# A change to a kernel

A Trainium2 kernel in Tile. Each change is traced through the code before it is run; then its result is given, and at the end why.

## The inputs

From the reference program:

~~~python
D_MODEL = 1024
BATCH = 1
SEQ = 2048
DEPTH = 1
DEC_BATCH = 1
DEC_SEQ = 256
PAST_LEN = 128
D_PLE = 256
CHUNK = 64
N_DIR = 2
EPS = 1e-6
GLA_HEADS = 4
GLA_KEY = D_MODEL // 2
GLA_VAL = D_MODEL
GLA_DK = GLA_KEY // GLA_HEADS
GLA_DV = GLA_VAL // GLA_HEADS
GLA_RANK = 16
GLA_TAU = 16.0
SSD_WIDTH = D_MODEL
SSD_HEADDIM = 64
SSD_HEADS = SSD_WIDTH // SSD_HEADDIM
SSD_GROUPS = 4
SSD_HPG = SSD_HEADS // SSD_GROUPS
SSD_STATE = 128
SSD_CONV = 5
SSD_XBC = SSD_WIDTH + 2 * SSD_GROUPS * SSD_STATE
MIX_WIDTH = GLA_VAL + SSD_WIDTH
SPLIT_SIZES = (GLA_KEY, GLA_KEY, GLA_VAL, GLA_VAL, N_DIR * GLA_RANK,
               SSD_WIDTH, SSD_XBC, N_DIR * SSD_HEADS)
IN_WIDTH = (2 * GLA_KEY + 2 * GLA_VAL + N_DIR * GLA_RANK
            + SSD_WIDTH + SSD_XBC + N_DIR * SSD_HEADS)
kernel_name = "hybrid_gla_ssd_parallel_encoder"
_drawn_inputs = setup_inputs
def setup_inputs(seed: int = 0) -> dict:
    key = jax.random.key(seed)
    ks = jax.random.split(key, 24)
    nrm = jax.random.normal
    f32 = jnp.float32
    dt0 = jnp.exp(jax.random.uniform(ks[12], (DEPTH, N_DIR, SSD_HEADS), f32,
                                     float(np.log(1e-3)), float(np.log(1e-1))))
    return {
        "x_prompt": nrm(ks[0], (BATCH, SEQ, D_MODEL), f32),
        "x_sample": nrm(ks[1], (DEC_BATCH, DEC_SEQ, D_MODEL), f32),
        "p_prompt": nrm(ks[2], (DEPTH, BATCH, SEQ, D_PLE), f32),
        "p_sample": nrm(ks[3], (DEPTH, DEC_BATCH, DEC_SEQ, D_PLE), f32),
        "norm_g": 1.0 + 0.02 * nrm(ks[4], (DEPTH, D_MODEL), f32),
        "w_in": nrm(ks[5], (DEPTH, D_MODEL, IN_WIDTH), f32) * D_MODEL ** -0.5,
        "w_gla_gate": nrm(ks[6], (DEPTH, N_DIR, GLA_RANK, GLA_KEY), f32) * GLA_RANK ** -0.5,
        "b_gla_gate": 0.1 * nrm(ks[7], (DEPTH, N_DIR, GLA_KEY), f32),
        "gla_onorm_g": 1.0 + 0.02 * nrm(ks[8], (DEPTH, GLA_DV), f32),
        "conv_w": nrm(ks[9], (DEPTH, SSD_CONV, SSD_XBC), f32) * SSD_CONV ** -0.5,
        "conv_b": 0.02 * nrm(ks[10], (DEPTH, SSD_XBC), f32),
        "dt_bias": dt0 + jnp.log(-jnp.expm1(-dt0)),
        "a_log": jnp.log(jax.random.uniform(ks[11], (DEPTH, N_DIR, SSD_HEADS), f32, 1.0, 16.0)),
        "d_skip": 1.0 + 0.1 * nrm(ks[13], (DEPTH, SSD_HEADS), f32),
        "ssd_norm_g": 1.0 + 0.02 * nrm(ks[14], (DEPTH, SSD_WIDTH), f32),
        "w_out": nrm(ks[15], (DEPTH, MIX_WIDTH, D_MODEL), f32) * MIX_WIDTH ** -0.5,
        "w_ple_gate": nrm(ks[16], (DEPTH, D_MODEL, D_MODEL), f32) * D_MODEL ** -0.5,
        "w_ple_proj": nrm(ks[17], (DEPTH, D_PLE, D_MODEL), f32) * D_PLE ** -0.5,
        "ple_norm_g": 1.0 + 0.02 * nrm(ks[18], (DEPTH, D_MODEL), f32),
        "final_norm_g": 1.0 + 0.02 * nrm(ks[19], (D_MODEL,), f32),
    }
def setup_inputs(seed=0):
    import zlib
    import numpy as np
    out = dict(_drawn_inputs(seed))
    spreads = {}
    factors = {'norm_g': 2.942,
     'b_gla_gate': 4.23,
     'gla_onorm_g': 23.759,
     'conv_b': 20.976,
     'ssd_norm_g': 42.888,
     'ple_norm_g': 200.0,
     'final_norm_g': 22.763,
     'd_skip': 63.655}
    for name, (base, spread) in spreads.items():
        noise = np.random.default_rng([zlib.crc32(name.encode()), seed]).standard_normal(out[name].shape)
        drawn = base * np.exp(spread * noise) if base else spread * noise
        out[name] = __import__('jax').numpy.asarray(drawn.astype(out[name].dtype))
    for name, factor in factors.items():
        out[name] = (out[name] * factor).astype(out[name].dtype)
    return out
~~~

## The kernel

This version passes the check below. Parts that the changes do not touch are left out, as marked.

~~~python
import math
from contextlib import ExitStack
import concourse.bass as bass
import concourse.tile as tile
from concourse import mybir
from concourse._compat import with_exitstack
F32 = mybir.dt.float32
F32R = mybir.dt.float32r
AF = mybir.ActivationFunctionType
ALU = mybir.AluOpType
PSUM = bass.MemoryType.PSUM
DRAM = bass.MemoryType.DRAM
P = 128
T = 256
C = 128
NBP, NBS = 8, 1
# ... lines 17 to 22 stand in the diff
QS = 128 ** -0.5
CLAMP = -40.0 * TAU
@with_exitstack
def hybrid(ctx, tc, xT, pT, wsec, wsmall, wlast, wproj, wgate, bgate, norm_g, gla_g,
           conv_w, conv_b, dt_bias, a_log, d_skip, ssd_g, ple_g, fin_g, levels, out):
    nc = tc.nc
    ve, sc, po, te, sy = nc.vector, nc.scalar, nc.gpsimd, nc.tensor, nc.sync
    const = ctx.enter_context(tc.tile_pool(name="const", bufs=1))
    dram = ctx.enter_context(tc.tile_pool(name="scratch", bufs=1, space=DRAM))
    wpool = ctx.enter_context(tc.tile_pool(name="wpool", bufs=1))
    upool = ctx.enter_context(tc.tile_pool(name="upool", bufs=1))
    pp = ctx.enter_context(tc.tile_pool(name="pp", bufs=1, space=PSUM))
    banks = {"pj": 4, "p1": 3, "p2": 1}
    def bank(tag, shape, name):
        return pp.tile(shape, F32, name=name, tag=tag, bufs=banks[tag])
    uD = [dram.tile([P, KT, T], F32, name=f"uD{b}") for b in range(NB)]
    lrD = [dram.tile([96, T], F32, name=f"lrD{b}") for b in range(NB)]
    fbD = [dram.tile([32, T], F32, name=f"fbD{b}") for b in range(NB)]
    tmD = [dram.tile([P, 4, 48], F32, name=f"tmD{b}") for b in range(NB)]
    ebD = [dram.tile([32, T], F32, name=f"ebD{b}") for b in range(NB)]
    mixD = [dram.tile([8, P, 2, T], F32, name=f"mixD{b}") for b in range(NB)]
    ssD = [dram.tile([8, 1, T], F32, name=f"ssD{b}") for b in range(NB)]
    rD = [dram.tile([NH, T], F32, name=f"rD{b}") for b in range(NB)]
    zD = [dram.tile([P, 2, T], F32, name=f"zD{b}") for b in range(NB)]
    UD = [[dram.tile([P, 2, T], F32, name=f"UD{b}_{q}") for q in range(2)] for b in range(NB)]
    SbD = [dram.tile([2, P, T], F32, name=f"SbD{b}") for b in range(NB)]
    hD = [dram.tile([P, KT, T], F32, name=f"hD{b}") for b in range(NB)]
    h1D = [dram.tile([P, KT, T], F32, name=f"h1D{b}") for b in range(NB)]
    ident = const.tile([P, P], F32, name="ident")
    po.memset(ident, 0.0)
    po.affine_select(out=ident, in_=ident, compare_op=ALU.not_equal, fill=1.0, base=0,
# ... lines 54 to 56 left out
    po.memset(mask, 1.0)
    ve.tensor_copy(one, mask[:, 0, 0:1])
    ones = one.to_broadcast([P, P])
    po.memset(mask, 0.0)
    po.affine_select(out=mask[:, 0, :], in_=mask[:, 0, :], compare_op=ALU.is_gt, fill=1.0, base=0,
                     pattern=[[-1, C]], channel_multiplier=1)
    po.affine_select(out=mask[:, 1, :], in_=mask[:, 1, :], compare_op=ALU.is_ge, fill=1.0, base=0,
# ... lines 64 to 89 left out
    dtb = vec("dtb", dt_bias, [32, 1])
# ... lines 91 to 96 left out
    po.affine_select(out=dirm[:, 0:1], in_=dirm[:, 0:1], compare_op=ALU.is_ge, fill=0.0, base=15,
                     pattern=[[0, 1]], channel_multiplier=-1)
    po.affine_select(out=dirm[:, 1:2], in_=dirm[:, 1:2], compare_op=ALU.is_ge, fill=0.0, base=-16,
                     pattern=[[0, 1]], channel_multiplier=1)
# ... lines 101 to 111 left out
            raw = upool.tile([P, 4, T], F32, name=f"wr_{tag}_{kh}", tag="uraw", bufs=2)
            sy.dma_start(raw, src[kh])
            hi, lo = (wpool.tile([P, 4, T], F32R, name=f"w{q}_{tag}_{kh}", tag=f"w{q}", bufs=8) for q in "hl")
# ... lines 115 to 120 left out
    def load_u(src, name, hi_eng):
        u = new_u(name)
        for kh in range(2):
            raw = upool.tile([P, 4, T], F32, name=f"{name}_r{kh}", tag="uraw", bufs=2)
            sy.dma_start(raw, src[:, 4 * kh:4 * kh + 4, :])
            split(raw, u[kh][0], u[kh][1], hi_eng, po)
        return u
# ... lines 128 to 137 left out
    def total(ps, x, tag, name, hi_eng, lo_eng):
        hl = tmp(tag, [P, 2, T], name, F32R)
        hi, lo = hl[:, 0, :], hl[:, 1, :]
        split(x, hi, lo, hi_eng, lo_eng)
        te.matmul(ps, lhsT=ones, rhs=hi, start=True, stop=False)
        te.matmul(ps, lhsT=ones, rhs=lo, start=False, stop=True)
# ... lines 144 to 151 left out
    def proj_f(w, u, name):
        ps = bank("pj", [P, 2, T], name)
        mm3_bank(ps, lambda f: wcols(w, f), lambda f: ucols(u))
        return ps
    def proj_t(w, u, name):
        ps = bank("pj", [P, 2, T], name)
# ... lines 158 to 160 left out
        sc.activation(r, ss, AF.Ln, bias=e[:, 0:1], scale=1.0 / n)
        sc.activation(r, r, AF.Exp, scale=-0.5)
    def seq_edges(b):
        return b in (0, NBP), b in (NBP - 1, NB - 1)
    with ExitStack() as mctx:
        mp = mctx.enter_context(tc.tile_pool(name="mix", bufs=1))
        bufs = {"t4k": 2, "dk": 6, "tm": 2, "zo": 4, "eb": 2, "mx": 7, "q1": 3, "lr": 2, "y1": 10, "qd": 10, "ac": 12,
                "Us": 1, "Ul": 2, "S1": 2, "S2": 2, "xr": 2, "xc": 2, "ad": 3, "wg": 1, "tot": 3, "hl": 1}
        def tmp(tag, shape, name, dt=F32):
            return mp.tile(shape, dt, name=name, tag=tag, bufs=bufs[tag])
# ... lines 171 to 173 left out
        for q in ("h", "l"):
            wsm.append(tmp("mx", [P, KT, 64], f"wsm_{q}", F32R))
        split(raw, wsm[0], wsm[1], ve, ve)
        def prep_load(b):
            if b % 2 == 0:
                xs = [tmp("xr", [P, 4, T], f"p{b}x{kh}") for kh in range(2)]
                for kh in range(2):
                    sy.dma_start(xs[kh], xT[b][:, 4 * kh:4 * kh + 4, :])
                return [xs[n // 2][:, 2 * (n % 2):2 * (n % 2) + 2, :] for n in range(4)]
            xs = [tmp("zo", [P, 2, T], f"p{b}x{n}") for n in range(4)]
# ... lines 184 to 190 stand in the diff
                sq = tmp("t4k", [P, 2, 2, T], f"{nm}sq{kh}")
                for n in range(2):
                    sc.activation(sq[:, n], xs[2 * kh + n], AF.Square)
                eng.tensor_tensor(sq[:, 0], sq[:, 0], sq[:, 1], ALU.add)
# ... lines 195 to 202 stand in the diff
            u = new_u(nm + "u")
            for n, x in enumerate(xs):
                for f in range(2):
                    ve.scalar_tensor_tensor(x[:, f, :], x[:, f, :], g_in[:, 2 * n + f:2 * n + f + 1], r, ALU.mult,
                                            ALU.mult)
                sy.dma_start(uD[b][:, 2 * n:2 * n + 2, :], x)
                k = slice(2 * (n % 2), 2 * (n % 2) + 2)
                split(x, u[n // 2][0][:, k], u[n // 2][1][:, k], sc, (ve, po)[n // 2])
            return u
        def prep_small(b, u):
            nm = f"g{b}"
            ps = bank("pj", [64, T], nm + "ps")
            mm3(ps, lambda k: (wsm[0][:, k, :], wsm[1][:, k, :]), ucols(u))
            lr = tmp("lr", [96, T], nm + "lr", F32R)
            sc.activation(lr[32:64], ps[32:64], AF.Copy)
# ... lines 218 to 229 stand in the diff
            ve.scalar_tensor_tensor(ed, xd, 0.0, ed, ALU.max, ALU.add)
            st = tmp("q1", [96, T], nm + "st")
            po.tensor_copy(st[32:64], ed)
            ad = xd
            ve.tensor_scalar(ad, ed, aneg[:, 0:1], None, ALU.mult)
            for c in range(2):
                cs = slice(c * C, (c + 1) * C)
                ve.tensor_tensor_scan(fw[:, cs], ad[:, cs], zero[0:32], 0.0, ALU.add, ALU.add)
                rev = lambda t: bass.AP(t.tensor, t[:, c * C + C - 1:c * C + C].offset, [list(t.ap[0]), [-1, C]])
                ve.tensor_tensor_scan(rev(tl), rev(ad), zero[0:32], 0.0, ALU.add, ALU.add)
            ve.tensor_scalar(tl, tl, dirm[:, 1:2], None, ALU.mult)
            ve.scalar_tensor_tensor(st[0:32], fw, dirm[:, 0:1], tl, ALU.mult, ALU.add)
            sy.dma_start(fbD[b], st[0:32])
            for c in range(2):
                cs = slice(c * C, (c + 1) * C)
                sc.activation(tl[:, cs], st[0:32, cs], AF.Exp, scale=-1.0, bias=fw[:, c * C + C - 1:c * C + C])
            ve.tensor_tensor(st[64:96], tl, ed, ALU.mult)
            ex = fw
            sc.activation(ex, st[0:32], AF.Exp)
            sy.dma_start(ebD[b], ex)
            pt = bank("p2", [P, 2, 96], nm + "pt")
            for c in range(2):
                te.transpose(pt[:, c, :], st[:, c * C:(c + 1) * C], ident[0:96, 0:96])
            tm = tmp("q1", [P, 4, 48], nm + "tm")
            for c in range(2):
# ... lines 255 to 266 stand in the diff
        def chunks(d):
            return (0, 1) if d == 0 else (1, 0)
        def fresh(d, b, c):
            first, last = seq_edges(b)
            return (first and c == 0) if d == 0 else (last and c == 1)
# ... lines 272 to 276 left out
        def state_step(s, d, b, c, a, U, nm, eng):
            old = None if fresh(d, b, c) else s.S[d]
            S = tmp("S1" if d == s.d1 else "S2", [P, T], nm)
            if old is None:
                copy(eng, S, U)
            elif s.kind == "g":
                ve.scalar_tensor_tensor(S, old, a, U, ALU.mult, ALU.add)
            else:
                eng.tensor_tensor(S.rearrange("p (r e) -> p r e", e=64), old.rearrange("p (r e) -> p r e", e=64),
                                  a.unsqueeze(2).to_broadcast([P, 4, 64]), ALU.mult)
                eng.tensor_tensor(S, S, U, ALU.add)
            s.S[d] = S
        def chunk_sums(cm, la, bound, op):
            for c in range(2):
                cs = slice(c * C, (c + 1) * C)
                ve.tensor_tensor_scan(cm[:, 0, cs], la[:, 0, cs], bound, 0.0, ALU.add, op)
                rev = lambda t: bass.AP(t.tensor, t[:, 1, c * C + C - 1:c * C + C].offset, [list(t.ap[0]), [-1, C]])
                ve.tensor_tensor_scan(rev(cm), rev(la), bound, 0.0, ALU.add, op)
        def gate_weights(h, nm):
            raw = tmp("q1", [96, 2, P], nm + "wgr")
            po.memset(raw, 0.0)
# ... lines 298 to 300 left out
            wg = tmp("wg", [96, 2, P], nm + "wg", F32R)
            ve.tensor_copy(wg, raw)
            ve.tensor_tensor(wg[64:96], raw[64:96], wg[64:96].bitcast(F32), ALU.subtract)
            return wg
        def load_lr(b, nm):
            lr = tmp("lr", [96, T], nm, F32R)
            sy.dma_start(lr.bitcast(F32), lrD[b])
            return lr
        def log_decay(nm, wg, lr, bias):
            pg = bank("pj", [P, 2, T], nm + "pg")
            e = tmp("dk", [P, 2, T], nm + "e")
            m = tmp("dk", [P, 2, T], nm + "m")
            for d in range(2):
                te.matmul(pg[:, d, :], lhsT=wg[:, d, :], rhs=lr, start=True, stop=True)
                sc.activation(e[:, d, :], pg[:, d, :], AF.Abs, bias=bias[:, d:d + 1])
                ve.tensor_scalar(m[:, d, :], pg[:, d, :], bias[:, d:d + 1], 0.0, ALU.add, ALU.min)
            sc.activation(e, e, AF.Exp, scale=-1.0)
            sc.activation(e, e, AF.Ln, bias=1.0)
            po.tensor_tensor(m, m, e, ALU.subtract)
            return m, e
        def gla_decay(s, b, wg, lr):
            nm = f"s{s.i}b{b}d"
            m, e = log_decay(nm, wg, lr, bg[:, s.h])
            cm = e
            chunk_sums(cm, m, floor, ALU.max)
            ve.tensor_tensor(fmin, fmin, cm[:, 0, C - 1::C], ALU.min)
            ve.tensor_tensor(fmin, fmin, cm[:, 1, 0::C], ALU.min)
            E = tmp("dk", [P, 2, T], nm + "E")
            sc.activation(E, cm, AF.Exp, scale=1.0 / TAU)
            sc.activation(m, cm, AF.Exp, scale=-1.0 / TAU)
            s.E[b] = (E, m)
        def gla_qk(s, b, pq):
            nm = f"s{s.i}b{b}q"
            d1, d2 = s.d1, 1 - s.d1
            storage(s, b)
            E, En = s.E[b]
            q1 = tmp("q1", [P, T], nm + "q1")
            qt = {d1: q1, d2: s.qd[b]}
# ... lines 339 to 347 left out
            for c in range(2):
                ve.tensor_copy(s.ac[b][:, c, 0:1], acol(d2, c))
                ve.tensor_copy(s.ac[b][:, c, 1:2], acol(d1, c))
            s.E[b] = (qt, q1, kt, kh)
        def gla_first(s, b, v):
            d1, d2 = s.d1, 1 - s.d1
            nm = f"s{s.i}b{b}f"
            qt, q1, kt, kh = s.E.pop(b)
            pa = bank("p1", [P, 2, 2, C], nm + "pa")
            for c in range(2):
                for d in range(2):
                    cs = slice(c * C, (c + 1) * C)
                    te.matmul(pa[:, c, d, :], lhsT=kt[:, d, cs], rhs=qt[d][:, cs], start=True, stop=True,
                              skip_group_check=True)
            am = tmp("mx", [P, 2, 2, C], nm + "am")
            ve.tensor_tensor(am, pa, mask.unsqueeze(1).to_broadcast([P, 2, 2, C]), ALU.mult)
            att = am[:, :, 0, :]
            po.tensor_tensor(att, am[:, :, 0, :], am[:, :, 1, :], ALU.add)
            pt = bank("p1", [P, 2, 2, C], nm + "pt")
            for d in range(2):
                for c in range(2):
# ... lines 369 to 374 stand in the diff
                cs = slice(c * C, (c + 1) * C)
                pu = bank("p1", [P, 2, T], f"{nm}pu{c}")
                for d in (d1, d2):
                    te.matmul(pu[:, d, :], lhsT=kT[:, d, c, :], rhs=v[:, c, :], start=True, stop=True,
                              skip_group_check=True)
                inter = not fresh(d1, b, c)
                for f in range(2):
                    te.matmul(py[:, c, f, :], lhsT=v[:, c, f * P:(f + 1) * P], rhs=att[:, c, :], start=True,
                              stop=not inter, skip_group_check=True)
                    if inter:
                        te.matmul(py[:, c, f, :], lhsT=s.S[d1][:, f * P:(f + 1) * P], rhs=q1[:, cs], start=False,
                                  stop=True, skip_group_check=True)
                state_step(s, d1, b, c, s.ac[b][:, c, 1:2], pu[:, d1, :], f"{nm}S{c}", ve)
# ... lines 388 to 393 stand in the diff
            xr, js = s.xr[b], slice(2 * j, 2 * j + 2)
            sc.activation(xr[:, js, 2:T + 2], ps, AF.Copy)
            first, last = seq_edges(b)
            if first:
                po.memset(xr[:, js, 0:2], 0.0)
            if last:
                po.memset(xr[:, js, T + 2:T + 4], 0.0)
# ... lines 401 to 406 left out
        def ssd_conv(s, b, j):
# ... lines 408 to 414 left out
            for f, t in enumerate(tiles):
                x = xr[:, 2 * j + f]
                sc.activation(cc[:, f, :], x[:, 0:T], AF.Identity, scale=cw[:, t, 0:1], bias=cb[:, t:t + 1])
                sc.activation(c4[:, f, :], x[:, 4:T + 4], AF.Copy, scale=cw[:, t, 4:5])
            for f, t in enumerate(tiles):
                for k in range(1, 4):
                    ve.scalar_tensor_tensor(cc[:, f, :], xr[:, 2 * j + f, k:k + T], cw[:, t, k:k + 1], cc[:, f, :],
                                            ALU.mult, ALU.add)
            po.tensor_tensor(cc, cc, c4, ALU.add)
            th = c4
            sc.activation(th, cc, AF.Tanh)
            if j == 0:
                xc = s.xc[b] = tmp("xc", [P, 3, T], nm + "xc")
                ve.scalar_tensor_tensor(xc[:, 0:2], th, 1.0, cc, ALU.add, ALU.mult)
                y1 = s.y1[b].rearrange("p c f i -> p f c i")
                for f in range(2):
                    ve.tensor_scalar(y1[:, f], xc[:, f, :].rearrange("p (c i) -> p c i", c=2),
                                     dsk[:, 2 * g + f:2 * g + f + 1], None, ALU.mult)
            else:
# ... lines 434 to 440 stand in the diff
            for hh in range(2):
                sy.dma_start(t[64 * hh:64 * hh + 64],
                             bass.AP(src.tensor, src.offset + (16 * d + 4 * g + hh) * T, [[0, 64], [2 * T, 2], [1, T]]))
            return t
        def ssd_first(s, b, xc):
            d1, d2, g = s.d1, 1 - s.d1, s.h
            nm = f"s{s.i}b{b}f"
            Bf, Cf = xc[:, 2, :], s.qd[b]
            pb = bank("p1", [P, 2, 2, C], nm + "pb")
            pcb, pbt = pb[:, 0], pb[:, 1]
            pxt = bank("p1", [P, 2, 2, C], nm + "pxt")
            for c in range(2):
                cs = slice(c * C, (c + 1) * C)
                te.matmul(pcb[:, c, :], lhsT=Bf[:, cs], rhs=Cf[:, cs], start=True, stop=True, skip_group_check=True)
            for c in range(2):
                cs = slice(c * C, (c + 1) * C)
                for f in range(2):
                    te.transpose(pxt[:, c, f, :], xc[:, f, cs], ident)
# ... lines 459 to 462 left out
            xt = tmp("mx", [P, 2, T], nm + "xt")
            sc.activation(xt, pxt.rearrange("p c f e -> p c (f e)"), AF.Copy)
            tm = tmp("tm", [P, 2, 3, 2, 4], nm + "tm")
            sy.dma_start(tm.rearrange("p c k d r -> p (c k d r)"), tmD[b][:, g, :])
            xh = []
            for d in range(2):
                t = tmp("mx", [P, 2, T], f"{nm}xh{d}")
# ... lines 470 to 473 left out
                xh.append(t)
            bt = tmp("q1", [P, 2, C], nm + "bt")
            sc.activation(bt, pbt, AF.Copy)
            src = fbD[b]
            ad = tmp("ad", [P, 2, 2, 4], nm + "ad")
            Gs = {}
            for c in chunks(s.d1):
                fb = tmp("t4k", [P, 2, 4, C], f"{nm}fb{c}")
# ... lines 482 to 484 left out
                sc.activation(ad[:, 0, c, :], fb[:, 0, :, C - 1], AF.Exp)
                sc.activation(ad[:, 1, c, :], fb[:, 1, :, 0], AF.Exp)
# ... lines 487 to 489 left out
                po.tensor_tensor(sg, sg, cum, ALU.subtract)
# ... lines 491 to 494 left out
                G = tmp("mx", [P, 4, C], f"{nm}G{c}")
                for r in range(4):
                    sc.activation(G[:, r, :], cbm[:, c, 1, :], AF.Copy, scale=col(1, 1, r))
                    ve.scalar_tensor_tensor(G[:, r, :], cbm[:, c, 0, :], col(1, 0, r), G[:, r, :], ALU.mult, ALU.add)
# ... lines 499 to 504 stand in the diff
                pi = bank("p1", [P, 2, 2, C], nm + "pi")
                e1 = ebc(d1, g, b, nm + "e1")
            U = tmp("Us", [P, 2, T], nm + "U")
            for c in chunks(d1):
                cs = slice(c * C, (c + 1) * C)
                pu = bank("p1", [P, 2, T], f"{nm}pu{c}")
                for d in (d1, d2):
                    te.matmul(pu[:, d, :], lhsT=bt[:, c, :], rhs=xh[d][:, c, :], start=True, stop=True,
                              skip_group_check=True)
                for r in range(4):
                    te.matmul(py[64 * (r % 2):64 * (r % 2) + 64, c, r // 2, :], lhsT=xt[:, c, 64 * r:64 * r + 64],
                              rhs=Gs[c][:, r, :], start=True, stop=True, skip_group_check=True)
                if not fresh(d1, b, c):
                    for f in range(2):
                        te.matmul(pi[:, c, f, :], lhsT=s.S[d1][:, f * P:(f + 1) * P], rhs=Cf[:, cs], start=True,
                                  stop=True, skip_group_check=True)
# ... lines 521 to 526 stand in the diff
                    t = e1.rearrange("p f (c i) -> p c f i", c=2)[:, c]
                    ve.tensor_tensor(t, pi[:, c], t, ALU.mult)
# ... lines 529 to 539 stand in the diff
            o = tmp("zo", [P, 2, T], nm + "o")
            ov = o.rearrange("p f (c i) -> p c f i", c=2)
            y1 = s.y1.pop(b)
            for c in chunks(d2):
                cs = slice(c * C, (c + 1) * C)
                if not fresh(d2, b, c):
                    for f in range(2):
                        te.matmul(pf[:, c, f, :], lhsT=s.S[d2][:, f * P:(f + 1) * P], rhs=s.qd[b][:, cs], start=True,
                                  stop=True, skip_group_check=True)
                a = s.ac[b][:, c, 0:1] if s.kind == "g" else s.ac[b][:, c, :]
                if fresh(d2, b, c):
                    s.S[d2] = U[:, c, :]
                else:
                    state_step(s, d2, b, c, a, U[:, c, :], f"{nm}S{c}", po)
                if fresh(d2, b, c):
                    po.tensor_copy(ov[:, c], y1[:, c])
                elif s.kind == "g":
                    ve.tensor_tensor(ov[:, c], pf[:, c], y1[:, c], ALU.add)
                else:
# ... lines 559 to 565 stand in the diff
            sc.activation(o, o if kind == "g" else w, AF.Square)
# ... lines 567 to 575 stand in the diff
            ve.scalar_tensor_tensor(zz, zz, 1.0, pz, ALU.add, ALU.mult)
            return zz
        def rows(dst, src):
            for h in range(dst.shape[1]):
                sy.dma_start(dst[:, h, :], bass.AP(src.tensor, src.offset + h * T, [[0, P], [1, T]]))
        def mix_block(b, half, r, name):
            u = new_u(name)
            for kh in range(2):
                raw = upool.tile([P, 4, T], F32, name=f"{name}_r{kh}", tag="uraw", bufs=2)
# ... lines 585 to 590 left out
                split(raw, u[kh][0], u[kh][1], sc, po)
            return u
        def gla_mix(b, nm):
            rc = tmp("lr", [NH, T], nm + "rc")
            sy.dma_start(rc, ssD[b][0:NH, 0])
            rstd(rc, rc, 256.0, eps[0:NH])
            sy.dma_start(rD[b], rc)
            r = [tmp("zo", [P, 2, T], f"{nm}r{j}") for j in range(2)]
            for j in range(2):
# ... lines 600 to 606 stand in the diff
            return pairs[n]
# ... lines 608 to 614 stand in the diff
            prev, nxt = secs[i - 1] if i else None, secs[i + 1] if i < 7 else None
# ... lines 616 to 666 stand in the diff
                        wg = gate_weights(nxt.h, f"s{i + 1}")
                elif n == NB // 2:
                    wo.append(load_w(wlast[0], "oa0"))
                if last and s.kind == "s" and nxt is not None:
                    lrs = [load_lr(b2, f"s{i + 1}b{b2}lr") for b2 in nxt.order[:2]]
# ... lines 672 to 678 stand in the diff
            ve.tensor_tensor(att, pa, ident, ALU.mult)
            B = C // 2
            for l in range(7):
                n = C // (2 * B)
                ex = tmp("q1", [P, 2, C], f"{nm}ex{l}")
# ... lines 684 to 694 left out
                pa = bank("p1", [P, C], f"{nm}pa{l}")
                te.matmul(pa, lhsT=ex[:, 1], rhs=ex[:, 0], start=True, stop=True)
                am = tmp("q1", [P, C], f"{nm}am{l}")
                ve.tensor_tensor(am, pa, lv[:, l, :], ALU.mult)
                ve.tensor_tensor(att, att, am, ALU.add)
                B //= 2
        def gla_exact(h):
            nm = "x"
            w = {}
            for n, key in enumerate(("qk", "v", "z")):
                w[key] = []
                for kh in range(2):
                    t = (tmp("xr", [P, 4, T], f"{nm}w{key}{kh}") if n == 0 else
                         upool.tile([P, 4, T], F32, name=f"{nm}w{key}{kh}", tag="uraw" if n == 1 else "uh",
                                    bufs=n + 1))
                    sy.dma_start(t, wsec[6 * h + n, kh])
                    w[key].append(t)
            lv = tmp("t4k", [P, 7, C], nm + "lv")
            sy.dma_start(lv, levels)
            wg = gate_weights(h, nm)
            bias = tmp("tot", [P, 2], nm + "bias")
            sy.dma_start(bias, bgate[h])
            def load(b, tag):
                u = [upool.tile([P, 4, T], F32, name=f"{nm}{tag}{b}{kh}", tag="ul", bufs=3) for kh in range(2)]
                for kh in range(2):
                    sy.dma_start(u[kh], uD[b][:, 4 * kh:4 * kh + 4, :])
# ... lines 721 to 725 left out
            def kv(b, u, tag):
                ps = bank("pj", [P, 2, T], f"{nm}{tag}pk{b}")
# ... lines 728 to 741 left out
            def update(b, c, d, cm, k, v, S, tag):
# ... lines 743 to 752 left out
                kT = tmp("q1", [P, C], n + "kT")
# ... lines 754 to 757 left out
                ve.scalar_tensor_tensor(S2, S, tot[:, 1:2], pu, ALU.mult, ALU.add)
                return S2
            def state0(n):
                S = tmp("S1", [P, T], n)
                ve.memset(S, 0.0)
                return S
            for b in range(NB - 1, -1, -1):
                u = load(b, "a")
                pk, v = kv(b, u, "a")
                k = tmp("q1", [P, T], f"{nm}ak{b}")
                sc.activation(k, pk[:, 1, :], AF.Copy)
                cm = decays(b, "a")
                for c in (1, 0):
                    if fresh(1, b, c):
                        S = state0(f"{nm}aS0{b}")
                    sy.dma_start(SbD[b][c], S)
                    S = update(b, c, 1, cm, k, v, S, "a")
            for b in range(NB):
# ... lines 776 to 778 left out
                pz = bank("pj", [P, 2, T], f"{nm}pz{b}")
                for f in range(2):
                    px_f(pz[:, f, :], "z", f, u)
                zz = gate_z(pz, f"{nm}z{b}", "zo")
                qk = tmp("mx", [P, 2, T], f"{nm}qk{b}")
                sc.activation(qk[:, 0, :], pq[:, 0, :], AF.Copy, scale=QS)
                sc.activation(qk[:, 1, :], pq[:, 1, :], AF.Copy)
# ... lines 786 to 791 left out
                for c in range(2):
                    cs = slice(c * C, (c + 1) * C)
                    if fresh(0, b, c):
                        S = state0(f"{nm}bS0{b}")
                    Sb = tmp("Ul", [P, T], f"{nm}Sb{b}{c}")
                    sy.dma_start(Sb, SbD[b][c])
                    att = tmp("q1", [P, C], f"{nm}att{b}{c}")
                    exact_att(f"{nm}{b}{c}", att, q, k, cm, cs, lv)
                    py = bank("p1", [P, 2, C], f"{nm}py{b}{c}")
                    for f in range(2):
                        fs = slice(f * P, (f + 1) * P)
                        te.matmul(py[:, f, :], lhsT=v[:, c, fs], rhs=att, start=True, stop=False, skip_group_check=True)
                        te.matmul(py[:, f, :], lhsT=S[:, fs], rhs=qt[:, 0, cs], start=False, stop=False,
                                  skip_group_check=True)
                        te.matmul(py[:, f, :], lhsT=Sb[:, fs], rhs=qt[:, 1, cs], start=False, stop=True,
# ... lines 807 to 813 stand in the diff
                rows(rs[j], ssD[b][NH + 2 * j:NH + 2 * j + 2, 0])
            po.tensor_tensor(rs[0], rs[0], rs[1], ALU.add)
            r = rs[0][:, 0, :]
            po.tensor_tensor(r, r, rs[0][:, 1, :], ALU.add)
            rstd(r, r, 1024.0, eps4)
            return mix_block(b, 1, lambda k: r, nm + "m")
        def full_rstd(acc, nm):
            ps = bank("p1", [P, T], nm + "ps")
            x, y = acc[:, 0, :], acc[:, 1, :]
            ve.tensor_tensor(x, x, y, ALU.add)
            total(ps, x, "hl", nm + "hl", ve, ve)
            r = tmp("q1", [P, T], nm + "r")
            rstd(ps, r, 1024.0, eps)
            return r
        def embed(b, wp, nm):
# ... lines 829 to 836 left out
            for n in range(4):
                sy.dma_start(h[n], hD[b][:, 2 * n:2 * n + 2, :])
                k = slice(2 * (n % 2), 2 * (n % 2) + 2)
                split(h[n], uh[n // 2][0][:, k], uh[n // 2][1][:, k], ve, po)
            e, acc = [], tmp("xc", [P, 2, T], nm + "acc")
            for n in range(4):
                ps = bank("p1", [P, 2, T], f"{nm}pe{n}")
# ... lines 844 to 846 left out
                e.append(tmp("mx", [P, 2, T], f"{nm}e{n}"))
                for f in range(2):
                    sc.activation(e[n][:, f, :], ps[:, f, :], AF.Copy, scale=g_ple[:, 2 * n + f:2 * n + f + 1])
                sq = acc if n == 0 else tmp("zo", [P, 2, T], f"{nm}sq{n}")
                sc.activation(sq, ps, AF.Square)
                if n:
                    po.tensor_tensor(acc, acc, sq, ALU.add)
# ... lines 854 to 857 left out
        def output(nm, wo, u, first):
            s = secs[-1]
            wo2, wg = [], []
            for b in range(NB - 1, -1, -1):
                u2 = gla_mix(b - 1, f"{nm}a{b - 1}") if b else ssd_mix(0, f"{nm}b0")
# ... lines 863 to 869 stand in the diff
                        wo2.append(load_w(wlast[4 + m], f"{nm}ob{m}"))
                if first:
# ... lines 872 to 878 stand in the diff
                if b + 1 < NB:
                    u2 = ssd_mix(b + 1, f"{nm}b{b + 1}")
                else:
                    nxt = embed(0, wp, f"{nm}l0")
# ... lines 883 to 889 stand in the diff
                        wg.append(load_w(wlast[8 + m], f"{nm}g{m}"))
                if b == NB // 2:
                    for j in range(2):
                        raw = upool.tile([P, 2, 512], F32, name=f"{nm}wpr{j}", tag="uraw", bufs=2)
                        sy.dma_start(raw, wproj[:, :, 512 * j:512 * j + 512])
                        split(raw, wp[0][j], wp[1][j], sc, ve)
                u = u2
            for b in range(NB):
                h, uh, e = nxt
                eng = po if b + 1 < NB else ve
                if b + 1 < NB:
                    nxt = embed(b + 1, wp, f"{nm}l{b + 1}")
                t = f"{nm}l{b}"
                acc2 = tmp("Ul", [P, 2, T], t + "acc2")
                for m in range(4):
                    ps = proj_f(wg[m], uh, f"{t}pg{m}")
                    th = tmp("dk", [P, 2, T], f"{t}th{m}")
                    sc.activation(th, ps, AF.Tanh, scale=0.5)
                    ve.scalar_tensor_tensor(e[m], th, 1.0, e[m], ALU.add, ALU.mult)
                    eng.tensor_tensor(h[m], h[m], e[m], ALU.add)
                    sq = acc2 if m == 0 else tmp("dk", [P, 2, T], f"{t}sr{m}")
                    sc.activation(sq, h[m], AF.Square)
                    if m:
                        eng.tensor_tensor(acc2, acc2, sq, ALU.add)
                    for f in range(2):
                        sc.activation(h[m][:, f, :], h[m][:, f, :], AF.Copy, scale=g_fin[:, 2 * m + f:2 * m + f + 1])
# ... lines 916 to 921 left out
        pn = bank("p1", [1, 2], "pn")
# ... lines 923 to 925 left out
        ve.tensor_tensor(cnt[:, 0:1], cnt[:, 0:1], cnt[:, 1:2], ALU.add)
# ... lines 927 to 929 left out
        with tc.If(nc.values_load(flag[0:1, 0:1], min_val=0, max_val=2 * P) > 0):
            with tc.For_i(0, NH, 1) as h:
                gla_exact(h)
            output("x", [load_w(wlast[m], f"xoa{m}") for m in range(4)], gla_mix(NB - 1, "xa8"), False)
def _layout(inputs):
    import numpy as np
    a = {n: np.asarray(v) for n, v in inputs.items()}
    def feat_major(m):
        return np.ascontiguousarray(m.reshape(NB, T, -1, P).transpose(0, 3, 2, 1))
# ... lines 939 to 948 left out
    q, k, v, zg, lr, zs, xbc, dt = [w[:, offs[n]:offs[n + 1]] for n in range(8)]
# ... lines 950 to 975 left out
def _build(shapes):
    import concourse.bacc as _bacc
    nc = _bacc.Bacc("TRN2", target_bir_lowering=False, num_devices=1)
    args = [nc.dram_tensor(n, s, F32, kind="ExternalInput").ap() for n, s in shapes.items()]
    args.append(nc.dram_tensor("out", (NB, P, KT, T), F32, kind="ExternalOutput").ap())
# ... lines 981 to 991 left out
~~~

## The check

Each version is built for the chip and then run in the instruction-level simulator with its race detector on. The run must end, and the outputs must be finite and agree with the reference within bounds. A version can fail by a data race, a semaphore race, a deadlock, NaN or inf, wrong values, a read of memory that it has not written, or a refusal by the build. The simulator fills memory that was never written with NaN and refuses most reads of bytes that still belong to an earlier tile. Tile gives a tile its slot at its first write; tiles of one tag take their slots in the order in which the code first writes them, while other ready work may be reordered; a deadlock over slots is found when the kernel is built.

## Change 1, to the kernel above

~~~diff
--- before.py
+++ after.py
@@ -17,6 +17,7 @@
 NB = NBP + NBS
 NT = NB * T
 KT = 8
+QMAX = 2
 NH = 4
 EPS = 1e-6
 TAU = 16.0
@@ -184,7 +185,7 @@
             for n in range(4):
                 sy.dma_start(xs[n], xT[b][:, 2 * n:2 * n + 2, :])
             return xs
-        def prep(b, xs):
+        def prep_sums(b, xs):
             nm = f"p{b}"
             sqs = []
             for kh, eng in enumerate((po, ve)):
@@ -195,8 +196,11 @@
                 sqs.append(sq)
             sums = tmp("xc", [P, 2, T], nm + "s")
             ve.tensor_tensor(sums, sqs[0][:, 0], sqs[1][:, 0], ALU.add)
+            ve.tensor_tensor(sums[:, 0, :], sums[:, 0, :], sums[:, 1, :], ALU.add)
+            return sums
+        def prep_u(b, xs, sums):
+            nm = f"p{b}"
             s, r = sums[:, 0, :], sums[:, 1, :]
-            ve.tensor_tensor(s, s, r, ALU.add)
             ps = bank("p2", [P, T], nm + "ps")
             total(ps, s, "hl", nm + "hl", ve, ve)
             rstd(ps, r, 1024.0, eps)
@@ -218,12 +222,12 @@
             sc.activation(lr[64:96], ps[32:64], AF.Copy)
             ve.tensor_tensor(lr[0:32], ps[32:64], lr[32:64].bitcast(F32), ALU.subtract)
             sy.dma_start(lrD[b], lr.bitcast(F32))
-            return lr, ps
-        def prep_dt(b, ps):
+            dts = tmp("t4k", [32, 4, T], f"t{b}dt")
+            ve.tensor_scalar(dts[:, 0, :], ps[0:32], dtb[:, 0:1], None, ALU.add)
+            return lr, dts
+        def prep_dt(b, dts):
             nm = f"t{b}"
-            dts = tmp("t4k", [32, 4, T], nm + "dt")
             xd, ed, fw, tl = (dts[:, k, :] for k in range(4))
-            ve.tensor_scalar(xd, ps[0:32], dtb[:, 0:1], None, ALU.add)
             sc.activation(ed, xd, AF.Abs)
             sc.activation(ed, ed, AF.Exp, scale=-1.0)
             sc.activation(ed, ed, AF.Ln, bias=1.0)
@@ -255,12 +259,18 @@
                 ve.tensor_copy(tm[:, :, 24 * c:24 * c + 24].rearrange("p g (k r) -> p k g r", r=4),
                                pt[:, c, :].rearrange("p (k g r) -> p k g r", g=4, r=4))
             sy.dma_start(tmD[b], tm)
+        queue = []
+        def behind(n):
+            if n:
+                queue.pop(0)()
+                if len(queue) > QMAX:
+                    queue.pop(0)()
         class Sec:
             def __init__(self, i):
                 self.i, self.kind, self.h = i, "gs"[i % 2], i // 2
                 self.d1 = i % 2
                 self.y1, self.qd, self.ac = {}, {}, {}
-                self.S = {0: None, 1: None}
+                self.S, self.done = {0: None, 1: None}, set()
                 self.E, self.xr, self.xc = {}, {}, {}
                 self.ms = self.h if self.kind == "g" else NH + self.h
                 self.order = list(range(NB)) if self.d1 == 0 else list(range(NB - 1, -1, -1))
@@ -369,6 +379,10 @@
                     te.transpose(pt[:, d, c, :], kh[:, d, c * C:(c + 1) * C], ident)
             kT = kh.rearrange("p d (c k) -> p d c k", c=2)
             sc.activation(kT, pt, AF.Copy)
+            queue.insert(0, lambda: gla_first2(s, b, v, att, kT, q1))
+        def gla_first2(s, b, v, att, kT, q1):
+            d1, d2 = s.d1, 1 - s.d1
+            nm = f"s{s.i}b{b}f"
             py = bank("p1", [P, 2, 2, C], nm + "py")
             U = tmp("Us", [P, 2, T], nm + "U")
             for c in chunks(d1):
@@ -388,6 +402,7 @@
                 sc.activation(U[:, c, :], pu[:, d2, :], AF.Copy)
             sc.activation(s.y1[b], py, AF.Copy)
             sy.dma_start(UD[b][s.i % 2], U)
+            s.done.add(b)
         def ssd_raw(s, b, j, ps):
             if j == 0:
                 s.xr[b] = tmp("xr", [P, 4, T + 4], f"xr{s.i}_{b}")
@@ -434,7 +449,7 @@
                 xc = s.xc.pop(b)
                 ve.scalar_tensor_tensor(xc[:, 2, :], th[:, 0, :], 1.0, cc[:, 0, :], ALU.add, ALU.mult)
                 ve.scalar_tensor_tensor(s.qd[b], th[:, 1, :], 1.0, cc[:, 1, :], ALU.add, ALU.mult)
-                ssd_first(s, b, xc)
+                queue.append(lambda: ssd_first(s, b, xc))
         def ebc(d, g, b, nm):
             t = tmp("eb", [P, 2, T], nm)
             src = ebD[b]
@@ -499,6 +514,10 @@
                 po.tensor_tensor(G, G, sg, ALU.mult)
                 Gs[c] = G
             ve.tensor_copy(s.ac[b], ad[:, 1 - s.d1])
+            queue.insert(0, lambda: ssd_first2(s, b, Cf, ad, xt, xh, bt, Gs))
+        def ssd_first2(s, b, Cf, ad, xt, xh, bt, Gs):
+            d1, d2, g = s.d1, 1 - s.d1, s.h
+            nm = f"s{s.i}b{b}f"
             py = bank("p1", [P, 2, 2, C], nm + "py")
             pi = None
             if not all(fresh(d1, b, c) for c in range(2)):
@@ -521,6 +540,7 @@
                 state_step(s, d1, b, c, ad[:, d1, c, :], pu[:, d1, :], f"{nm}S{c}", ve)
                 sc.activation(U[:, c, :], pu[:, d2, :], AF.Copy)
             sy.dma_start(UD[b][s.i % 2], U)
+            s.done.add(b)
             y1 = s.y1[b]
             for c in range(2):
                 if not fresh(d1, b, c):
@@ -529,11 +549,13 @@
                     po.tensor_tensor(y1[:, c], y1[:, c], t, ALU.add)
             ve.tensor_tensor(y1, py, y1, ALU.add)
         def second_loads(s, b):
+            assert b in s.done
             nm = f"s{s.i}b{b}l"
             U = tmp("Ul", [P, 2, T], nm + "U")
             sy.dma_start(U, UD[b][s.i % 2])
             return U, ebc(1 - s.d1, s.h, b, nm + "e2") if s.kind == "s" else None
-        def second(s, b, zz, U, e2):
+        def second(s, b, zz, loads):
+            U, e2 = loads or second_loads(s, b)
             d2 = 1 - s.d1
             nm = f"s{s.i}b{b}l"
             pf = bank("p2", [P, 2, 2, C], nm + "pf")
@@ -559,7 +581,7 @@
                     ve.tensor_tensor(ov[:, c], pf[:, c], e2.rearrange("p f (c i) -> p c f i", c=2)[:, c], ALU.mult)
                     po.tensor_tensor(ov[:, c], ov[:, c], y1[:, c], ALU.add)
             emit(s.kind, b, s.ms, o, zz, pf)
-        def emit(kind, b, ms, o, zz, ps):
+        def emit(kind, b, ms, o, zz, ps, later=True):
             w = zz
             po.tensor_tensor(w, o, zz, ALU.mult)
             sy.dma_start(mixD[b][ms], w)
@@ -567,9 +589,14 @@
             sq, row = o[:, 0, :], o[0:1, 1, :]
             po.tensor_tensor(sq, sq, o[:, 1, :], ALU.add)
             ps = ps[:, 0].rearrange("p f i -> p (f i)")
-            total(ps, sq, "hl", f"e{kind}{b}_{ms}hl", sc, po)
-            sc.activation(row, ps[0:1, :], AF.Copy)
-            sy.dma_start(ssD[b][ms], row)
+            def finish():
+                total(ps, sq, "hl", f"e{kind}{b}_{ms}hl", sc, po)
+                sc.activation(row, ps[0:1, :], AF.Copy)
+                sy.dma_start(ssD[b][ms], row)
+            if later:
+                queue.insert(0, finish)
+            else:
+                finish()
         def gate_z(pz, nm, tag):
             zz = tmp(tag, [P, 2, T], nm + "zz")
             sc.activation(zz, pz, AF.Tanh, scale=0.5)
@@ -600,7 +627,7 @@
                 rows(r[j], rD[b][2 * j:2 * j + 2])
             return mix_block(b, 0, lambda k: r[k // 4][:, k // 2 % 2, :], nm + "m")
         pairs, wo = {}, []
-        need = lambda i: [(3 * i - 1, "z")] * (i > 0) + [(3 * i, "a"), (3 * i + 1, "b")] + [(23, "y")] * (i == 0)
+        need = lambda i: [(3 * i, "a"), (3 * i + 1, "b"), (3 * i - 1, "z") if i else (23, "y")]
         def get_w(n):
             if n not in pairs:
                 pairs[n] = load_w(wsec[n], f"n{n}")
@@ -608,7 +635,8 @@
         secs = [Sec(i) for i in range(8)]
         sc.preload_act_table_set("natural_log_exp_and_others")
         with tc.high_priority():
-            u = prep(0, prep_load(0))
+            xs = prep_load(0)
+            u = prep_u(0, xs, prep_sums(0, xs))
         xs = prep_load(1)
         wg = gate_weights(0, "s0")
         for i, s in enumerate(secs):
@@ -616,51 +644,61 @@
             hi_eng = ve if s.kind == "g" else sc
             for n, _ in need(i):
                 get_w(n)
-            if i > 0:
-                ld = second_loads(prev, s.order[0])
+            ld = None
+            if i == 0:
+                lr, pdt = prep_small(0, u)
+                gla_decay(s, 0, wg, lr)
+                prep_dt(0, pdt)
             for n, b in enumerate(s.order):
                 last = n == NB - 1
-                if i == 0:
-                    lr, pdt = prep_small(b, u)
-                    gla_decay(s, b, wg, lr)
-                    u2 = load_u(uD[nxt.order[0]], "u0n", hi_eng) if last else prep(b + 1, xs)
-                    if b + 2 < NB:
-                        xs = prep_load(b + 2)
+                if i == 0 and not last:
+                    sums = prep_sums(b + 1, xs)
                 elif not last:
                     b2 = s.order[n + 1]
-                    ld2 = second_loads(prev, b2)
                     if s.kind == "g" and n + 2 < NB:
                         lrs.append(load_lr(s.order[n + 2], f"s{i}b{s.order[n + 2]}lr"))
                     u2 = load_u(uD[b2], f"u{i}_{b2}", hi_eng)
-                    if s.kind == "g":
-                        gla_decay(s, b2, wg, lrs.pop(0))
                 elif nxt is not None:
                     u2 = load_u(uD[nxt.order[0]], f"u{i}n", hi_eng)
                 else:
                     u2 = gla_mix(NB - 1, "fa8")
                 for g, (wn, what) in enumerate(need(i)):
-                    w = get_w(wn)
+                    w, late = get_w(wn), len(queue)
                     if what in "zy":
                         zz = gate_z(proj_f(w, u, f"p{what}{i}_{b}"), f"{what}{i}_{b}", "zo" if what == "z" else "eb")
+                        behind(late)
                         if what == "z":
-                            second(prev, b, zz, *ld)
+                            queue.append(lambda a=(prev, b, zz, ld): second(*a))
                         else:
                             sy.dma_start(zD[b], zz)
                     elif s.kind == "g" and what == "a":
                         gla_qk(s, b, proj_f(w, u, f"pq{i}_{b}"))
+                        behind(late)
                     elif s.kind == "g":
                         v = tmp("xr" if i else "mx", [P, 2, T], f"v{i}_{b}")
                         sc.activation(v, proj_t(w, u, f"pv{i}_{b}"), AF.Copy)
-                        gla_first(s, b, v)
+                        behind(late)
+                        queue.append(lambda a=(s, b, v): gla_first(*a))
                     else:
                         ssd_raw(s, b, 0 if what == "a" else 1, proj_f(w, u, f"px{what}{i}_{b}"))
+                        behind(late)
+                    if i == 0 and not last:
+                        if g == 0:
+                            u2 = prep_u(b + 1, xs, sums)
+                            if b + 2 < NB:
+                                xs = prep_load(b + 2)
+                        elif g == 1:
+                            lr, pdt = prep_small(b + 1, u2)
+                        else:
+                            gla_decay(s, b + 1, wg, lr)
+                            prep_dt(b + 1, pdt)
+                    elif g == 1 and s.kind == "g" and not last:
+                        gla_decay(s, b2, wg, lrs.pop(0))
                     if last and nxt is not None:
                         for m, _ in [m for m in need(i + 1) if m[0] not in pairs][:1]:
                             get_w(m)
                     elif last:
                         wo.append(load_w(wlast[g + 1], f"oa{g + 1}"))
-                if i == 0:
-                    prep_dt(b, pdt)
                 if n == NB // 2 and i < 7:
                     get_w(need(i + 1)[0][0])
                     if s.kind == "s":
@@ -672,7 +710,7 @@
                     gla_decay(nxt, nxt.order[0], wg, lrs.pop(0))
                 u = u2
                 if i > 0 and not last:
-                    ld = ld2
+                    ld = second_loads(prev, b2)
         def exact_att(nm, att, q, k, cm, cs, lv):
             pa = bank("p1", [P, C], nm + "pd")
             te.matmul(pa, lhsT=k[:, cs], rhs=q[:, cs], start=True, stop=True)
@@ -807,7 +845,7 @@
                                   skip_group_check=True)
                     sc.activation(o[:, :, cs], py, AF.Copy)
                     S = update(b, c, 0, cm, k, v, S, "b")
-                emit("g", b, h, o, zz, bank("p2", [P, 2, 2, C], f"{nm}ps{b}"))
+                emit("g", b, h, o, zz, bank("p2", [P, 2, 2, C], f"{nm}ps{b}"), False)
         def ssd_mix(b, nm):
             rs = [tmp("zo", [P, 2, T], f"{nm}r{j}") for j in range(2)]
             for j in range(2):
@@ -863,7 +901,9 @@
                 for m in range(4):
                     x = tmp("dk", [P, 2, T], f"{nm}x{b}_{m}")
                     sy.dma_start(x, xT[b][:, 2 * m:2 * m + 2, :])
+                    late = len(queue)
                     ps = proj_f(wo[m], u, f"{nm}oa{b}_{m}")
+                    behind(late)
                     ve.tensor_tensor(x, ps, x, ALU.add)
                     sy.dma_start(h1D[b][:, 2 * m:2 * m + 2, :], x)
                     if b == 0:
@@ -872,7 +912,7 @@
                     bb = NB - 1 - b
                     zz = tmp("zo", [P, 2, T], f"{nm}zz{bb}")
                     sy.dma_start(zz, zD[bb])
-                    second(s, bb, zz, *second_loads(s, bb))
+                    queue.append(lambda a=(s, bb, zz, None if bb == 0 else second_loads(s, bb)): second(*a))
                 u = u2
             wp = [[tmp("xr" if q == 0 else "t4k", [P, 2, 512], f"{nm}wp{q}{j}", F32R) for j in range(2)] for q in range(2)]
             for b in range(NB):
@@ -883,7 +923,9 @@
                 for m in range(4):
                     h = tmp("dk", [P, 2, T], f"{nm}h{b}_{m}")
                     sy.dma_start(h, h1D[b][:, 2 * m:2 * m + 2, :])
+                    late = len(queue)
                     ps = proj_f(wo2[m], u, f"{nm}ob{b}_{m}")
+                    behind(late)
                     ve.tensor_tensor(h, ps, h, ALU.add)
                     sy.dma_start(hD[b][:, 2 * m:2 * m + 2, :], h)
                     if b == NB - 1:
~~~

### Trace

1. The diff, in order.
- `QMAX = 2`. `prep` becomes `prep_sums` (tags t4k, xc) and `prep_u` (bank p2, tags hl and those of `new_u`).
- `prep_small` allocates `dts` (t4k) and reads `ps[0:32]` itself.
- `queue`/`behind`: pops one closure if the queue was non-empty, then one more if over `QMAX` remain. `Sec.done` is new.
- `gla_first` and `ssd_first` split; second halves go to the queue front (p1 banks, Us, S1, eb for kind s, `UD`). `ssd_conv` appends `ssd_first`.
- `second_loads` asserts `b in s.done` (tag Ul, and eb for kind s). `second` takes `loads` or loads for itself.
- `emit` defers its sum (hl, p2 bank, `ssD`).
- `need` puts z last. The section loop starts with `ld = None`, queues `second`, and loads for the next block at the iteration's end.
- `output` uses the same queue.

2. Do the closures bind the right values? The loop uses defaults: `lambda a=(prev, b, zz, ld): second(*a)`. `gla_first2`, `ssd_first2` and `finish` close over locals of their own call, and `ps` in `emit` is rebound before `finish` is made. Closed.

3. Does the moved `ps[0:32]` read keep its bytes? `ve.tensor_scalar(dts[:, 0, :], ps[0:32], ...)` now comes right after `ps` is filled, and `xd` is that same slice 0 in `prep_dt`. PSUM input, SBUF output, 4-byte: legal for VectorE. `prep_u` reads `sums[:, 0, :]` after `prep_sums` folded slice 1 into it, then reuses slice 1 as `r`. Closed.

4. Queue contents, section 0 (order a, b, y). Names: G1/G2 for the GLA halves, F1/F2 for the SSD halves, S for a second, fin for its sum. At n=0, a and b find an empty queue; b appends G1. At y: G1 runs and leaves [G2]. At n=1, a pops G2. This repeats to n=8, which ends with [G2 of block 8].

5. Section 1 (kind s, order a, b, z). `ssd_raw`'s tail is left out; since the loop calls nothing else for the convolution, it must reach `ssd_conv`, which appends F1 at b before `behind(late)`.
- n=0: a pops G2, so block 8 is done. b leaves [F1_0]. z runs F1_0, giving [F2_0, S0].
- n=1: a runs F2_0. b: [S0, F1_1], S0 runs, [fin0, F1_1]. z: fin0, [F1_1, S1].
- n=2: a: [F2_1, S1]. b: F2_1, [S1, F1_2]. z: S1, [fin1, F1_2, S2].
- n=3: a: fin1. b: F1_2 then, with three left, F2_2; [S2, F1_3]. z: S2, [fin2, F1_3, S3].
- That is steady. n=8 ends with [fin7, F1_8, S8].

6. Ul in section 1. Bufs say `"Ul": 2`. S0 was queued with `ld` None, so its load is emitted when S0 runs, at n=1 b. The end of n=0 has already emitted `ld = second_loads(prev, b2)` for S1. Order of first writes: Ul for S1, Ul for S0, then Ul for S2 (end of n=1). Two slots hold S1's and S0's; S0 finishes and frees one. Closed here, with the self-loading tile one place late.

7. Section 2 (kind g, prev = section 1). G1 is appended after `behind` at b. Let T be the seconds of section 1.
- n=0: a pops fin7, [F1_8, S8]. b runs F1_8, [F2_8, S8, G1_0]. z runs F2_8, [S8, G1_0], append T0: [S8, G1_0, T0]. T0 carries `ld` None. End of n=0: `second_loads(prev, b2)` emits the load for T1; the assertion holds, as that block is done by then.
- n=1: a runs S8, which inserts fin8; three left, so fin8 runs too: [G1_0, T0]. b: [G2_0, T0, G1_1]. z: G2_0, [T0, G1_1, T1]. End of n=1: the load for T2.
- n=2: a pops T0, and only here `U, e2 = loads or second_loads(s, b)` emits T0's load.

8. Does Ul hold this order? First writes by tag order: S8's tile, T1's, T2's, T0's. S8's is released after S8. T1's and T2's then take both slots, and T0's needs one of them released.

9. Can T1 or T2 finish before T0? Section 1 has d1 = 1, so d2 = 0 and the seconds go forward from block 0. T0 at c=0 is fresh: `s.S[d2] = U[:, c, :]`. At c=1 `state_step(s, d2, b, c, a, U[:, c, :], ...)` writes a state from that U. T1 is block 1, where `fresh(0, 1, c)` is false for both chunks, since `seq_edges(1)` gives first False. Its matmul reads `s.S[d2]`, and its `state_step` multiplies `old` by the decay, `old` being T0's last state, before adding Ul. So T1's read of its tile waits on T0's state, which waits on T0's tile, which waits for a slot held by T1 or T2. T2 hangs on T1 in turn.

10. Could reordering of ready work break the circle? T0's DMA is not ready: its slot comes only after the two earlier tiles of its tag have been written, and both stay live until their last readers. No other tag or engine order enters, so every schedule meets it.

11. Does eb show the same? T is kind s, so `ebc(1 - s.d1, ...)` is part of each load: e2 for T1, for T2, then for T0, with `"eb": 2`. A second circle closes here, through the one p2 bank: T1's `pf` waits for T0's, whose reader needs T0's e2; S8 is kind g and has none.

12. Remaining places, briefly. `y1` and `qd` have 10 slots and now up to 11 or more wanted at once, because storage for block n precedes the pending seconds; those writes could wait while seconds proceed, as no second needs the newer block's tile. In `output`, a block-0 second is also queued with None loads, but at b = 7 it can be popped before many others queue. `ssd_mix(8)` comes after its second and fin have been popped. No further verdict needed there.

13. Weighing: the numerical moves close. The late load of the first second in section 2 meets two slots of Ul, and again two of eb, held by successors that need its state. This does not depend on timing and shows while slots are assigned, before any simulation. The forecast is a deadlock found by the build.

Verdict before the run: it deadlocks (chance of passing: 5 in 100).

### Result

The version deadlocked.

~~~text
DeadlockException: Deadlock detected!
Tile s3b6ftm_10110 (needed by I-10111, InstDMACopy from kernel.py::481) is waiting for a slot of tag 'tm' of pool 'mix' (bufs=2); all of that tag's slots are held by s3b7ftm_9780, s3b8ftm_9225.
Tile s3b7ffb1_9789 (needed by I-9790, InstDMACopy from kernel.py::498) is waiting for a slot of tag 't4k' of pool 'mix' (bufs=2); all of that tag's slots are held by s3b8ffb0_9255, s3b8ffb1_9234.
Tile s2b1qd_6685 (needed by I-6689, InstTensorScalarPtr from kernel.py::350) is waiting for a slot of tag 'qd' of pool 'mix' (bufs=10); all of that tag's slots are held by s1b0qd_5865, s1b1qd_5844, s1b2qd_5508, s1b3qd_5173, s1b4qd_4838, s1b5qd_4487, s1b6qd_4223, s1b7qd_3930, s1b8qd_3411, s2b0qd_6269.
Tile s1b0lU_6967 (needed by I-6968, InstDMACopy from kernel.py::555) is waiting for a slot of tag 'Ul' of pool 'mix' (bufs=2); all of that tag's slots are held by s1b1lU_6616, s1b2lU_6883.
Tile s1b0le2_6969 (needed by I-6970, InstDMACopy from kernel.py::457) is waiting for a slot of tag 'eb' of pool 'mix' (bufs=2); all of that tag's slots are held by s1b1le2_6618, s1b2le2_6885.
Tile v2_2_6993 (needed by I-7043, InstActivation from kernel.py::679) is waiting for a slot of tag 'xr' of pool 'mix' (bufs=2); all of that tag's slots are held by v2_0_6388, v2_1_6723.
Tile s2b6lr_7433 (needed by I-7434, InstDMACopy from kernel.py::317) is waiting for a slot of tag 'lr' of pool 'mix' (bufs=2); all of that tag's slots are held by s2b4lr_6888, s2b5lr_7160.
Tile s2b3dE_7076 (needed by I-7077, InstActivation from kernel.py::339) is waiting for a slot of tag 'dk' of pool 'mix' (bufs=6); all of that tag's slots are held by s2b1dE_6523, s2b1dm_6507, s2b2dE_6806, s2b2dm_6790, s2b3de_7059, s2b3dm_7060.
Tile u2_5_r1_7443 (needed by I-7444, InstDMACopy from kernel.py::126) is waiting for a slot of tag 'uraw' of pool 'upool' (bufs=2); all of that tag's slots are held by u2_4_r1_7170, u2_5_r0_7439.
[cut]
~~~

## Trying a fix

Steps 7 to 9 and 11 found this: s1b0lU and its partner s1b0le2 lack slots of Ul and eb (bufs=2 each), held by the loads of blocks 1 and 2. The first second must load when queued; section 2's F2_8 has run by then. The printed message is cut.

~~~diff
--- before.py
+++ after.py
@@ -669,5 +669,5 @@
                         behind(late)
                         if what == "z":
-                            queue.append(lambda a=(prev, b, zz, ld): second(*a))
+                            queue.append(lambda a=(prev, b, zz, ld or second_loads(prev, b)): second(*a))
                         else:
                             sy.dma_start(zD[b], zz)
~~~

Loads now come in the order of the seconds, so two slots of Ul and eb serve the chain. The pending first half runs at or before block 0's z in every section, so the assertion holds. In output, W0 loads before W1 already. The risk is qd, y1 or dk waits in sections 2 and 3, where storage precedes the freeing second; recounted, none of those seconds needs the waiting tile. Left-out lines leave some doubt. Chance of passing: 82 in 100.

The patched version passed the check.

The run confirms that the patched version builds, ends and agrees with the reference; it was not run on a chip. The patch cures the deadlock. It gives up only the first load's lateness. "must load when queued" is too strong: before the next block's load would do. "block 0's z" is block 8's in odd sections. In `output`, `None if bb == 0` keeps the idiom, harmless because W0 loads before W1.

## Why change 1 failed

The rule comes from the code and the build's message: a tag's slots go out in the order of first writes, so a tile must not come after as many tiles of its tag as there are slots when their readers depend on its own reader. Before the change, `ld = second_loads(prev, s.order[0])` stood ahead of the section's loop and of every `ld2`, so the first link of the state chain took its slot first.

On a chip. The build stops while the instructions are being ordered, so no program exists and nothing reaches a chip.

The trace in hindsight. Steps 7 to 9 decided it, and step 11's circle over eb is real as well.

The order of first writes in step 6 holds for the failing version. S0 and S1 form no such chain of states (section 0 has d1 = 0, its seconds run from block 8 down, but `fresh(1, 7, 1)` is true), so S1 does not read S0's state; two slots suffice there in any case, as S0's tile comes second. The patched version writes it first.

Step 8 holds too: S8's tile was loaded at the end of section 1's n=7, T1's at the end of section 2's n=0 and T2's at the end of its n=1, so T0's comes last.

Step 5 leaned on a left-out tail of `ssd_raw`, and the message speaks against its queue contents. `s1b1qd_5844` and `s1b0qd_5865` are numbered only 21 apart, where the other neighbours in section 1 are at least 264 apart, so it is likely that a block's convolution runs with the next block's `ssd_raw`, and the last two convolutions run together. Section 1 then ends with [F1_7, F1_8, S8], and the pop of fin7 at n=0 a in step 7 is wrong too: a of section 2's n=0 runs F1_7 and F2_7. From there the queue is [F1_8, S8] in both counts, so the rest of step 7 and the verdict stand.

To carry over. When a change defers a chain of state steps into a queue while prefetching their operands elsewhere, list the first writes of each tag and check that no link comes after as many later links as the tag has slots.
